# A change to a kernel

A Trainium2 kernel in raw Bass. Each change is traced through the code before it is run; then its result is given, and at the end why.

## The inputs

From the reference program:

~~~python
D_MODEL = 2048
BATCH = 1
SEQ = 256
DEPTH = 1
A_HEADS = 16
A_KV_HEADS = 4
A_HEAD_DIM = 64
A_GROUP = A_HEADS // A_KV_HEADS
WINDOW = 128
A_BLOCK = 128
A_Q_WIDTH = A_HEADS * A_HEAD_DIM
A_KV_WIDTH = A_KV_HEADS * A_HEAD_DIM
N_BUCKETS = 32
MAX_DISTANCE = 128
B_HEADS = 4
B_KEY_DIM = 128
B_VAL_DIM = 256
B_QK_WIDTH = B_HEADS * B_KEY_DIM
B_V_WIDTH = B_HEADS * B_VAL_DIM
B_GATE_RANK = 16
B_GATE_TAU = 16.0
B_CHUNK = 64
D_FF = -(-(8 * D_MODEL) // (3 * 256)) * 256
EPS = 1e-6
NEG_INF = -1e30
IN_SPLITS = (A_Q_WIDTH, A_KV_WIDTH, A_KV_WIDTH,
             B_QK_WIDTH, B_QK_WIDTH, B_V_WIDTH, B_GATE_RANK, B_V_WIDTH,
             D_MODEL, D_MODEL)
IN_WIDTH = sum(IN_SPLITS)
CHUNK = 64
Q_BLOCK = 128
ROPE_THETA = 500000.0
N_MEM = 256
MLA_HEADS = 8
MLA_NOPE = 128
MLA_ROPE = 64
MLA_V = 128
MLA_Q_LORA = 512
MLA_KV_LORA = 256
DSA_HEADS = 8
DSA_HEAD_DIM = 128
DSA_ROT = DSA_HEAD_DIM // 4
IDX_HEADS = 16
IDX_DIM = 64
IDX_ROT = IDX_DIM // 4
TOPK_MAX = 256
X_HEADS = 4
def setup_inputs(seed=0):
    out = dict(first_inputs(seed))
    for name, value in second_inputs(seed + 1).items():
        if name != "x":
            out[name + "_2"] = value
    return out
def setup_inputs(seed=0):
    import zlib
    import numpy as np
    out = dict(_drawn_inputs(seed))
    spreads = {}
    factors = {'sinks': 4.952,
     'gla_norm_g': 3.458,
     'g_cq_2': 8.0,
     'g_ckv_2': 8.0,
     'g_cross_2': 8.0,
     'g_mem_2': 8.0,
     'g_mlp_2': 9.563,
     'g_final_2': 7.934}
    for name, (base, spread) in spreads.items():
        noise = np.random.default_rng([zlib.crc32(name.encode()), seed]).standard_normal(out[name].shape)
        drawn = base * np.exp(spread * noise) if base else spread * noise
        out[name] = __import__('jax').numpy.asarray(drawn.astype(out[name].dtype))
    for name, factor in factors.items():
        out[name] = (out[name] * factor).astype(out[name].dtype)
    return out
~~~

## The kernel

This version passes the check below. Parts that the changes do not touch are left out, as marked.

~~~python
from contextlib import ExitStack
import numpy as np
import concourse.bass as bass
from concourse import mybir
F32 = mybir.dt.float32
F32R = mybir.dt.float32r
I32 = mybir.dt.int32
ALU = mybir.AluOpType
ACT = mybir.ActivationFunctionType
X = mybir.AxisListType.X
P = 128
SEQ, D = 256, 2048
NT = SEQ // P
DC = D // P
# ... lines 15 to 18 left out
CK = 2
COLS = 512
LINE = P
A_HEADS, A_KV, A_DIM = 16, 4, 64
G_HEADS, G_KEY, G_VAL, G_RANK, CHUNK = 4, 128, 256, 16, 64
MID = P // 2
M_HEADS, M_NOPE, M_ROPE, M_VAL = 8, 128, 64, 128
S_HEADS, S_DIM, S_ROT = 8, 128, 32
# ... lines 27 to 30 left out
PI_BELOW = float(np.nextafter(np.float32(np.pi), np.float32(0)))
ROUND = 1.5 * 2.0 ** 23
C_HEADS, C_DIM = 4, 128
D_FF1, D_FF2 = 5632, 8192
# ... lines 35 to 46 stand in the diff
    plain = (0, 4, 5, 6, 7)
    for x in PLAN:
        if x == "S":
            s += 1
# ... lines 51 to 64 left out
IN1_GB = IN1_GA + D
# ... lines 66 to 83 left out
    half = M_ROPE // 2
# ... lines 85 to 96 left out
TRANSPOSES = {
# ... lines 98 to 146 left out
def attention_slots(kind):
    a, n = GROUP0[kind], NGROUPS[kind]
    slots = []
    for j in range(n + 2):
# ... lines 151 to 153 left out
        if 0 <= j - 2 < n:
            slot.append(("output", a + j - 2))
        slots.append(slot)
    return slots
# ... lines 158 to 171 stand in the diff
        if x == "S":
            assert min(k) >= 1 and max(k) < len(plain)
            at = [n for n, y in enumerate(out) if y[0] in ("tile", "seven")]
            out[at[-1]:at[-1]] = [("half", h, q, group) for h in range(2)]
            i = at[-2] + (out[at[-2]][0] == "seven")
            out[i:i] = [("summed", sum(y[0] == "tile" for y in out[i:]), q, group)]
            out.append(("seven", b[0], b[1], q, group))
            q += 1
            continue
        j = int(x)
        out.append(("tile", dict(b[1], ahead=1) if j and k[0] < len(plain) else b[j], plain[k[j]]))
        k[j] += 1
# ... lines 184 to 191 stand in the diff
    return out, [("shared", c0, p, group) for p in range(part, 4)]
# ... lines 193 to 205 stand in the diff
def pieces_of_norm(n, j, ts=(0, 1)):
    return [s for t in ts for s in (("ssq", n, j, t), ("gained", n, j, t))]
def after_tiles(steps, placed):
    return [x for s in steps for x in [s] + (placed.get(s[2], []) if s[0] == "tile" else [])]
def into_norm(n, blocks, turns):
    out = []
    for j, b in enumerate(blocks):
        if b is None:
            continue
        steps = [("tile", b, k) for k in range(tiles_in(b))] + [("evac", b, (0, 1))]
        out += after_tiles(steps, {k: both(f"u{i}") for (jj, k), i in turns.items() if jj == j}) + pieces_of_norm(n, j)
    return out
def out_of_norm(n, first, whole=None):
    tiles = [("tile", first, k) for k in range(whole or tiles_in(first))]
# ... lines 220 to 225 stand in the diff
    T = lambda j, t: ("T", f"x{j}", t)
    ssq = lambda n, j: [("ssq", n, j, t) for t in range(NT)]
    roots = lambda n: [("rstd", n, t) for t in range(NT)]
    first = w(0, 512, "qkva", 0, {0: "x0a", 1: "x0b", 2: "x1", 4: "x2", 6: "x3"})
    part = lambda k, t: ("part", first[0][1], k, t)
# ... lines 231 to 239 stand in the diff
    for c0, n, skip in ((0, 384, G_RANK), (384, 320, 0), (704, 320, 0)):
# ... lines 241 to 248 stand in the diff
    slots += [[("state", h)] for h in (0, 2)]
# ... lines 250 to 274 stand in the diff
        one, rest = block_pair(w, k0, 24, 0, needs, turn, DOWN["plans"][0], g[0], {4 - i: both(x) for i, x in enumerate(last[::-1])})
        two, left_over = block_pair(w, k0, 24, 1024, (), turn, DOWN["plans"][1], g[1], {1 + i: [x] for i, x in enumerate(rest)})
# ... lines 277 to 283 stand in the diff
    g = group_of(REST_GLU, 0, 4, 20)
    norms = [pieces_of_norm(3, j) for j in range(4)]
    one, rest = block_pair("w_ffn_down", 24, 20, 0, hidden_needs("glu5", 5), 4, REST_GLU["plans"][0], g, {4: both("glu5")})
# ... lines 287 to 293 left out
    dense = []
# ... lines 295 to 298 left out
    dense = []
# ... lines 300 to 307 left out
    slots = [[], [], []] + [both(f"iq{j}") for j in range(2)] + [both("ik")]
# ... lines 309 to 314 left out
    dense = []
    for j in range(4):
        dense += block_steps("w_out_2", 0, 8, 512 * j, 512, "xT", 0, "add", 512 * j, () if j else ("a0", "a1"))
    slots = [both("sq0") + both("sk0")] + [both("sq1") + both("sk1")] + attention_slots("S") + [both("s0"), both("s1")]
    S += weave(dense, slots, 1)
    S += [("gain", 5)]
    steps = into_norm(5, [make_block("w_out_2", 8, 8, 512 * j, 512, "xT", 8, "add", 512 * j, () if j else ("s0", "s1"))
                          for j in range(4)], {(2, 1): 0, (2, 3): 1, (3, 2): 2})
# ... lines 323 to 335 left out
    early = dict(o[1], ahead=1)
    S += [("tile", o[0], 0), ("output", g + 2), ("output", g + 3), ("part", early, 0, 0), ("T", "co1", 0), ("part", early, 0, 1), ("lead",)]
    S += [("T", "co1", 1), ("tile", o[0], 1), ("evac", o[0], (0, 1))] + pieces_of_norm(6, 0)
# ... lines 339 to 348 left out
    one, rest = block_pair("w_down_2", 48, 16, 0, (None, None, "relu3", "relu4"), 8, REST_RELU["plans"][0], g,
# ... lines 350 to 353 left out
    last = make_block("w_down_2", 48, 16, 1536, 512, "hT", 0, "add", 1536, (), 8)
# ... lines 355 to 360 left out
def hidden_needs(name, n):
    return (None,) * (n - 1) + (name,)
UNIT_STEPS = ("T", "probs_T", "bias_row", "gate_z", "gate_sum", "gate_decay", "state", "gla_att",
# ... lines 364 to 370 stand in the diff
        at = dict(c, nth=seen.get(kind, 0))
        seen[kind] = at["nth"] + 1
        if kind in ("tile", "part"):
# ... lines 374 to 380 left out
            at["last"] = k == tiles_in(b) - 1
            c["lead"] += kind == "tile"
# ... lines 383 to 389 left out
            at["summed"] = held.get(at["tile"] - RING)
        elif kind == "lead":
            c["lead"] += 1
        elif kind in ("x_split", "h_split"):
# ... lines 394 to 404 left out
                    at["summed", h] = held.get(c["tile"] - RING)
# ... lines 406 to 417 left out
                s[1]["clear"] = c["tile"]
# ... lines 419 to 424 left out
        elif kind == "sums_back":
            c["back"] += 1
        elif kind == "x_sums":
# ... lines 428 to 433 stand in the diff
            c["block"] += 1 in s[2]
            c["hidden"] += 2 * (what == "relu2")
        elif kind == "ssq":
# ... lines 437 to 446 left out
        elif kind in ("rstd", "c_root", "gla_root"):
# ... lines 448 to 454 left out
        elif kind in UNIT_STEPS:
# ... lines 456 to 461 left out
            if kind == "T":
                if TRANSPOSES[s[1]][0] == "u":
                    j = TRANSPOSES[s[1]][1] // 512
                    at["gained"] = wrote.get(("gained", j, s[2]))
                    at["norm"] = wrote["norm"]
                wrote[s[1], s[2]] = c["unit"]
# ... lines 468 to 474 stand in the diff
            n = s[2] - 1 if kind == "swiglu_up" else s[2] // 2 - 1
            assert c["unit"] % 2 == 0 and (kind == "relu2_up" or c["block"] % 2 == 0), s
            per = 2 if kind == "swiglu_up" else 4
            assert c["lead"] == c["tile"] + LEAD
# ... lines 479 to 498 left out
def build(nc, t_in, out):
    SCHEDULE, TILES, LAST_UNIT, SHAPES, LANDED, SEVENTHS = schedule()
    ctx = ExitStack()
    with ctx:
        def sem(name):
            return ctx.enter_context(nc.semaphore(name))
# ... lines 505 to 514 left out
        stat = put("stat", [P, 128])
        sums = put("sums", [P, 9, NT, 4])
# ... lines 517 to 523 left out
        xT = (put("xT_hi", [P, DC, SEQ], F32R), put("xT_lo", [P, DC, SEQ], F32R))
# ... lines 525 to 527 left out
        K = 1024
        def arena(name, shape, at, dt=F32):
            return put(name, shape, dt, at=ARENA + int(at * K))
        unwanted = arena("unwanted", [P, 512], 104.5, mybir.dt.bfloat16)
        sigB = put("sigB", [P, NT, D], at=X0)
# ... lines 533 to 536 left out
        qkva = arena("qkva", [P, NT, 1536], 24)
# ... lines 538 to 565 left out
        hT = (arena("hT_hi", [P, 24, SEQ], 0, F32R), arena("hT_lo", [P, 24, SEQ], 24, F32R))
# ... lines 567 to 570 left out
        b_sum = arena("b_sum", [P, 4, COLS], 72)
# ... lines 572 to 576 left out
        N, M = max(DOWN["n"]), max(REST_GLU["n"] + REST_RELU["n"])
        h_sum_hi = arena("h_sum_hi", [P, 4, N, P], 48, F32R)
        h_sum_lo = arena("h_sum_lo", [P, 4, N, P], 48 + 2 * N, F32R)
        shared = arena("shared", [P, 2, COLS], 104)
        h_whole = arena("h_whole", [P, 2 * N, SEQ], 72)
        h_sum = arena("h_sum", [P, 4, N, P], 96 - 2 * N)
        HOME = {NEAR: dict(b_sum=b_sum, b_hi=b_sum_hi, b_lo=b_sum_lo, raw=s_raw, whole=h_whole, sum=h_sum, hi=h_sum_hi, lo=h_sum_lo,
                           shared=shared)}
        far = lambda name, shape, at, dt=F32: put(name, shape, dt, at=XT0 + at * K)
        HOME[FAR] = dict(b_sum=far("b_sum_far", [P, 4, COLS], 0), b_hi=far("b_sum_far_hi", [P, 4, COLS], 8, F32R),
                         b_lo=far("b_sum_far_lo", [P, 4, COLS], 16, F32R), raw=far("s_raw_far", [P, 2, CK, COLS], 24),
# ... lines 588 to 593 stand in the diff
        idx = arena("idx", [P, NT, 1104], 0)
        iqT = (arena("iqT_hi", [P, I_HEADS // 2, SEQ], 9, F32R), arena("iqT_lo", [P, I_HEADS // 2, SEQ], 17, F32R))
        ikT = (arena("ikT_hi", [P, 1, 2, SEQ], 59.25, F32R), arena("ikT_lo", [P, 1, 2, SEQ], 61.25, F32R))
        mqT = arena("mqT", [P, M_HEADS, SEQ], 0)
# ... lines 598 to 623 left out
        ckv = arena("ckv", [P, 2, NT, 512], 0)
# ... lines 625 to 629 left out
        acc = [[ctx.enter_context(nc.psum_tensor(f"acc{p}{t}", [P, 512], F32)) for t in range(NT)] for p in range(2)]
        bank = [ctx.enter_context(nc.psum_tensor(f"unit{i}", [P, 512], F32)) for i in range(2)]
        psS = ctx.enter_context(nc.psum_tensor("psS", [P, 2, 256], F32))
        psO = ctx.enter_context(nc.psum_tensor("psO", [P, 2, 256], F32))
# ... lines 634 to 641 left out
        acc_free = [[sem(f"acc{p}{t}_free") for t in range(NT)] for p in range(2)]
        unit_done = sem("unit_done")
        unit_hi = sem("unit_hi")
# ... lines 645 to 656 left out
        x_in, x_again_in = [None] + [sem(f"x_in{j}") for j in range(1, 4)], sem("x_again_in")
# ... lines 658 to 664 left out
        squares = sem("squares")
        gained = sem("gained")
# ... lines 667 to 672 left out
        la_ready = sem("la_ready")
        decay_exp = sem("decay_exp")
        gq_ready, gk_ready = sem("gq_ready"), sem("gk_ready")
        obg_tanh = sem("obg_tanh")
# ... lines 677 to 682 stand in the diff
        sums_kept, sums_back, shared_added = sem("sums_kept"), sem("sums_back"), sem("shared_added")
        b_summed, b_hi_split = sem("b_summed"), sem("b_hi_split")
        b_lo_split, shared_read, seven_done = sem("b_lo_split"), sem("shared_read"), sem("seven_done")
        angles_ready, trig_ready = sem("angles_ready"), sem("trig_ready")
# ... lines 687 to 691 left out
        def acc_ready(eng, b, t, last_tile):
            if t == 0:
                eng.wait_ge(acc0_done, b + 1)
            else:
                eng.wait_ge(tile_done, last_tile + 1)
        def block_read(eng, b, t):
            eng.wait_ge(acc_free[b % 2][t], b // 2 + 1)
# ... lines 699 to 708 left out
        def over_rms(norm, t):
            if norm is None:
                return 1.0
            c = 13 + 2 * t if norm == 4 else 4 * norm + t
            return stat[:, c:c + 1]
# ... lines 714 to 717 left out
        for s, at in SCHEDULE:
            if s[0] == "evac":
                BLOCK[s[1]["evac"], s[1]["arg"]] = at["block"]
        BUF = dict(qkva=qkva, gla=gla, glow=glow, idx=idx, c=c_sb, mq=mq, mkv=mkv, dsa=dsa, cqo=cqo)
        SRC = dict(x=x_sb, mem=mem_u, qkva=qkva, gla=gla, glow=glow, merged=sigA, idx=idx, c=c_sb, mout=mout, dsa=dsa, cqo=cqo)
        LHS = dict(memT=memT, xT=xT, yT=yT, cT=cT, coT=coT, hT=hT, aqT=aqT, iqT=iqT, mrT=mrT, akT=akT, ikT=ikT, krT=krT)
        DST = dict(glowT=glowT, gqT=gqT, gkT=gkT, mqT=mqT, mkT=mkT, sqT=sqT, skT=skT, ckT=ckT, cqT=cqT)
        SRC.update(hb0=hb[:, 0], hb1=hb[:, 1])
# ... lines 726 to 755 left out
        def attention(kind):
            if kind == "A":
                return s1, p1, pT1, A_DIM ** -0.5, A_DIM
            scale = {"M": (M_NOPE + M_ROPE) ** -0.5, "S": S_DIM ** -0.5, "C": C_DIM ** -0.5}[kind]
# ... lines 760 to 773 left out
        def left(b, nth, t):
            what, arg, n, ac = b["evac"], b["arg"], b["n"], acc[nth % 2][t]
            to = BUF[what][:, t, arg:arg + n]
            if what == "qkva" and arg < A_HEADS * A_DIM:
                return [(to.rearrange("p (r g d) -> p g r d", r=4, g=2), ac[:].rearrange("p (g r d) -> p g r d", r=4, g=2))]
            if what == "mq":
                heads = ac[:, 0:n].rearrange("p (i d) -> p i d", i=2)
# ... lines 781 to 786 stand in the diff
        def turned(name, bk, w, n):
            v = bank[bk][0:w, 0:n * P].rearrange("p (c q) -> p c q", q=P)
            return v[:, :, ::-1] if name[:2] in ("aq", "ya") else v
# ... lines 790 to 823 left out
        block = ctx.enter_context(nc.Block())
# ... lines 825 to 860 left out
                            sp.wait_ge(tile_done, group["clear"])
# ... lines 862 to 896 left out
        def _(pool):
            steps = [0]
            def after(ins):
                steps[0] += 1
                ins.then_inc(pool_step, 1)
                pool.wait_ge(pool_step, steps[0])
# ... lines 903 to 934 left out
            def input_sums(src, l0, n, total, to):
                for j in range(0, 2 * n, 2):
                    ins = pool.tensor_tensor(total[:, j:j + 2, :], src[0][:, l0 + j:l0 + j + 2, :].bitcast(F32),
                                             src[1][:, l0 + j:l0 + j + 2, :].bitcast(F32), ALU.add)
                after(ins)
                v, to = total[:, 0:2 * n], to[:, :, 0:n]
                v = v.rearrange("p (i c) (t q) -> p c t i q", c=2, q=P)
                pool.tensor_tensor(to[:, 3], v[:, 0, 0], v[:, 0, 1], ALU.subtract)
                after(pool.tensor_tensor(to[:, 0], v[:, 0, 1], v[:, 1, 1], ALU.add))
                after(pool.tensor_tensor(to[:, 1], to[:, 0], v[:, 0, 0], ALU.subtract))
                pool.tensor_tensor(to[:, 2], v[:, 1, 0], to[:, 1], ALU.subtract).then_inc(x_summed, 1)
            def b_sums(T, m0, p0, q, r):
                k, m = SEVEN_AT[q], 2 * (m0 + q)
                B = seven_weights(q)
# ... lines 949 to 952 left out
            for s, at in SCHEDULE:
# ... lines 954 to 1000 left out
                elif s[0] == "bias_row":
# ... lines 1002 to 1004 left out
                    for i in range(BIAS_PIECES):
                        h = i * BIAS_HEADS
                        pool.wait_ge(tile_done, at["tile"] + 2 + 4 * i)
                        pool.dma_start(bias[:, h:h + BIAS_HEADS, :],
                                       bass.AP(tensor=keep_bias, offset=h * C_BIASW,
                                               ap=[[1, P], [C_BIASW, BIAS_HEADS], [1, SEQ]])).then_inc(bias_in[i], 16)
# ... lines 1011 to 1020 left out
                    for t in range(NT):
                        pool.tensor_tensor(gla[:, t, 512:1024], gla[:, t, 512:1024], enb[:, t, :], ALU.mult).then_inc(
                            gk_ready, 1)
# ... lines 1024 to 1030 stand in the diff
                    t = s[1]
                    for arg in (0, 384, 704):
                        block_read(pool, BLOCK["obg", arg], t)
                    v = obg[:, t, :].rearrange("p (h v) -> p h v", h=G_HEADS)
# ... lines 1035 to 1037 left out
                elif s[0] == "evac" and s[1]["evac"] == "merge":
                    j = s[1]["arg"] // 512
                    for t in range(NT):
# ... lines 1041 to 1043 left out
                        pool.tensor_tensor(sigA[:, t, c], sigA[:, t, c], sigB[:, t, c], ALU.add).then_inc(
# ... lines 1045 to 1058 left out
                elif s[0] == "x_split":
                    pool.wait_ge(a_lo_split, at["sums"] + 1)
                    for i, v in enumerate((a_sum_hi, a_sum_lo)):
                        pool.dma_start(keep_sums[i], v[:].bitcast(F32).rearrange("p j i q -> p (j i q)")).then_inc(sums_kept, 16)
                elif s[0] == "h_sums":
                    _, group, units = s
# ... lines 1065 to 1072 stand in the diff
                        pool.dma_start(v[:].bitcast(F32).rearrange("p j i q -> p (j i q)"), keep_sums[i]).then_inc(sums_back, 16)
                elif s[0] == "summed" and s[3]["sums"] == "pool":
                    m, home = 2 * at["seven"], HOME[s[3]["home"]]
                    group_landed(pool, s, at)
                    pool.wait_ge(b_lo_split, m + 2)
                    pool.wait_ge(x_summed, at["sums"])
                    if s[2] == 0 and s[3]["clear"]:
                        pool.wait_ge(tile_done, s[3]["clear"])
                    B = group_weights(s, at)
                    pool.tensor_tensor(home["b_sum"][:, 0:2], B[:, 2:4], B[:, 0:4:2], ALU.subtract).then_inc(b_summed, 1)
                elif s[0] in ("swiglu_up", "relu2_up"):
                    _, n = loop_of(s)
                    pool.wait_ge(unit_done, at["unit"])
# ... lines 1086 to 1110 left out
        def _(act):
# ... lines 1112 to 1138 left out
            def loop_lead(T, p0, pos, r):
# ... lines 1140 to 1142 left out
                act.activation(w_hi[:, i % RING, c], src[:, c], ACT.Copy).then_inc(hi_split, 1)
            for s, at in SCHEDULE:
                U, B = at["unit"], at["block"]
                if s[0] == "lead" or s[0] == "tile":
# ... lines 1147 to 1150 left out
                elif s[0] == "half":
                    h, m, home = s[1], at["seven"], HOME[s[3]["home"]]
                    act.wait_ge(b_summed, 2 * m + h + 1)
                    if h == 0:
                        act.wait_ge(seven_done, m + 1)
                        act.wait_ge(a_lo_split, at["sums"])
                    act.activation(home["b_hi"][:, 2 * h:2 * h + 2], home["b_sum"][:, 2 * h:2 * h + 2], ACT.Copy).then_inc(b_hi_split, 1)
                elif s[0] == "shared" and s[2] == 0:
                    to = HOME[s[3]["home"]]["shared"]
                    act.wait_ge(seven_done, at["seven"] + 1)
# ... lines 1161 to 1166 stand in the diff
                elif s[0] == "h_split":
                    home, v = HOME[s[1]["home"]], slice(0, s[1]["summed"])
                    act.wait_ge(x_summed, at["sums"] + 1)
                    act.activation(home["hi"][:, :, v], home["sum"][:, :, v], ACT.Copy).then_inc(a_hi_split, 1)
                elif s[0] == "scaled" and s[2] < 2:
                    _, n, j, t = s
                    c = slice(512 * j, 512 * j + 512)
                    act.wait_ge(rstd_ready, at["root"] + 1)
                    act.wait_ge(gained, at["gained"] + 1)
                    act.activation(u[:, t, c], u[:, t, c], ACT.Copy, scale=stat[:, 4 * n + t:4 * n + t + 1]).then_inc(
                        result_ready[0], 1)
                elif s[0] == "gain_T":
                    act.wait_ge(gain_turned, 1)
                    act.activation(gain_T[:], psO[:, 0, 0:DC], ACT.Copy).then_inc(gain_T_ready, 1)
# ... lines 1181 to 1200 left out
                elif s[0] == "T":
# ... lines 1202 to 1218 left out
                    elif mode == "act":
                        act.wait_ge(unit_done, U + 1)
                        scale = G_KEY ** -0.5 if name == "gq" else 1.0
                        act.activation(DST[dst][0:w, i0:i0 + n, t * P:(t + 1) * P], turned(name, U % 2, w, n),
                                       ACT.Copy, scale=scale).then_inc(unit_free[U % 2], 1)
                elif s[0] == "evac":
# ... lines 1225 to 1231 stand in the diff
                            acc_free[b % 2][0], 1)
                    elif what in BUF and 0 in s[2]:
                        acc_ready(act, b, 0, last)
# ... lines 1235 to 1237 left out
                        ins.then_inc(acc_free[b % 2][0], 1)
                    elif what == "obg":
                        skip = G_RANK if arg == 0 else 0
                        for t in range(NT):
# ... lines 1242 to 1245 left out
                            act.activation(obg[:, t, arg:arg + n - skip], ac[t][:, skip:n], ACT.Tanh,
                                           scale=stat[:, 6 + t:7 + t]).then_inc(
                                obg_tanh, 1)
                    elif what in ("silu", "relu2"):
                        for t in range(NT):
                            acc_ready(act, b, t, last)
                            norm_known(act, s[1]["norm"], at["root"])
                            act.activation(sil[:, t, :] if what == "silu" else hb[:, arg, t, :], ac[t][:],
                                           ACT.Silu if what == "silu" else ACT.Relu,
                                           scale=over_rms(s[1]["norm"], t)).then_inc(acc_free[b % 2][t], 1)
# ... lines 1256 to 1381 left out
        def _(pe):
# ... lines 1383 to 1399 left out
            def seven_products(i, m, group, lhs, l0, sums_, halves, B, units, first, last, r):
                x = lambda t, c: [v[:, l0 + c, t * P:(t + 1) * P] for v in lhs]
                a = lambda j: [v[:, j] for v in sums_]
                w = lambda c, b: [v[:, (i + b) % RING, c, :] for v in (w_hi, w_lo)]
                s = lambda j: [v[:, j, :] for v in halves]
                flat = lambda v: v[:].rearrange("p i k -> p (i k)")
                def product(out_, left_, right, start=None):
                    for n, (l, k) in enumerate(((0, 0), (1, 0), (0, 1))):
                        ins = pe.matmul(out_, left_[l], right[k], start=bool(start) and n == 0, stop=start is not None and last and n == 2,
                                        skip_group_check=True)
                    return ins
                pe.wait_ge(lo_split, i + 1 + r * 16)
                product(acc[B % 2][0][:], x(0, 1), w(1, 0))
                if first:
                    pe.wait_ge(shared_read, group + 1 + r)
                product(flat(psS), x(0, 0), w(0, 0), first).then_inc(tile_done, 1)
                pe.wait_ge(lo_split, i + 2 + r * 16)
                product(acc[(B + 1) % 2][0][:], a(2), w(1, 1)).then_inc(tile_done, 1)
                pe.wait_ge(b_lo_split, 2 * m + 3 + r * (2 * SEVENS))
                product(flat(psO), a(0), s(0), first)
                pe.wait_ge(b_lo_split, 2 * m + 4 + r * (2 * SEVENS))
                product(acc[B % 2][1][:], x(1, 1), s(3))
                if first:
                    for t in range(NT):
                        pe.wait_ge(unit_free[t], units[0] - t * units[2] + r * units[1])
                product(bank[0][:], a(3), s(1), first)
                product(bank[1][:], a(1), s(2), first).then_inc(seven_done, 1)
# ... lines 1427 to 1497 left out
            for s, at in SCHEDULE:
                U, B = at["unit"], at["block"]
                if s[0] in UNIT_STEPS:
                    bank_free(U)
                    ps = bank[U % 2]
                    if at["shared"]:
                        pe.wait_ge(shared_read, at["shared"] + 1)
                if s[0] == "seven":
# ... lines 1506 to 1512 stand in the diff
                    if at["need"] is not None:
                        units_read(pe, at["need"])
                    if at["tile"] == 0:
# ... lines 1516 to 1531 left out
                               min(CK, b["kc"] - CK * k), b["n"], k == 0, at["last"], ts=(0, 1) if s[0] == "tile" else s[3:])
# ... lines 1533 to 1696 left out
        def _(dve):
            steps = [0]
            def after(ins):
                steps[0] += 1
                ins.then_inc(dve_step, 1)
                dve.wait_ge(dve_step, steps[0])
# ... lines 1703 to 1740 left out
            for s, at in SCHEDULE:
                U, B = at["unit"], at["block"]
                if s[0] == "lead" or s[0] == "tile":
# ... lines 1744 to 1793 left out
                elif s[0] == "T":
# ... lines 1795 to 1806 left out
                    elif mode == "gain":
                        dve.wait_ge(unit_hi, at["split"] + 1)
# ... lines 1809 to 1819 left out
                        dve.tensor_copy(DST[dst][0:w, i0:i0 + n, t * P:(t + 1) * P], turned(name, U % 2, w, n)).then_inc(
                            unit_free[U % 2], 1)
                elif s[0] == "evac":
# ... lines 1823 to 1829 stand in the diff
                            acc_free[b % 2][1], 1)
                    elif what in BUF and 1 in s[2]:
                        acc_ready(dve, b, 1, last)
                        norm_known(dve, s[1]["norm"], at["root"])
                        for to, src in left(s[1], b, 1):
                            ins = dve.tensor_scalar(to, src, over_rms(s[1]["norm"], 1), None, ALU.mult)
                        ins.then_inc(acc_free[b % 2][1], 1)
                    elif what == "obg":
                        skip = G_RANK if arg == 0 else 0
                        for t in range(NT):
                            dve.wait_ge(obg_tanh, 2 * (b - BLOCK["obg", 0]) + t + 1)
                            v = obg[:, t, arg:arg + n - skip]
                            dve.scalar_tensor_tensor(out=v, in0=v, scalar=1.0, in1=ac[t][:, skip:n], op0=ALU.add,
                                                     op1=ALU.mult).then_inc(acc_free[b % 2][t], 1)
# ... lines 1844 to 1875 left out
                elif s[0] == "summed":
                    m, sum_ = at["seven"], HOME[s[3]["home"]]["b_sum"]
                    B = group_weights(s, at)
                    if s[3]["sums"] == "dve":
                        group_landed(dve, s, at)
                        dve.wait_ge(x_summed, at["sums"])
                        dve.wait_ge(b_lo_split, 2 * m + 2)
                        if s[2] == 0 and s[3]["clear"]:
                            dve.wait_ge(tile_done, s[3]["clear"])
# ... lines 1885 to 1888 left out
                elif s[0] == "half":
                    h, m, home = s[1], at["seven"], HOME[s[3]["home"]]
                    v, sum_ = slice(2 * h, 2 * h + 2), home["b_sum"]
                    dve.wait_ge(b_hi_split, 2 * m + h + 1)
                    dve.tensor_tensor(home["b_lo"][:, v], sum_[:, v], home["b_hi"][:, v].bitcast(F32), ALU.subtract).then_inc(b_lo_split, 1)
                elif s[0] == "shared":
                    _, c0, part, group = s
                    to = HOME[group["home"]]["shared"]
                    x_ = lambda b, t: x_sb[:, t, c0 + 512 * b:c0 + 512 * b + 512]
                    p5 = psO[:].rearrange("p i k -> p (i k)")
# ... lines 1899 to 1904 stand in the diff
                        dve.tensor_tensor(to[:, 0], to[:, 1], p6, ALU.add)
                        after(dve.tensor_tensor(to[:, 1], to[:, 1], p5, ALU.add))
                    else:
                        for t in range(NT):
                            block_read(dve, at["block"] - 1, t)
                        if part == 2:
                            dve.tensor_tensor(x_(0, 1), x_(0, 1), to[:, 0], ALU.add)
                            dve.tensor_tensor(to[:, 0], to[:, 0], p5, ALU.add).then_inc(shared_read, 1)
                            after(dve.tensor_tensor(x_(1, 0), x_(1, 0), to[:, 1], ALU.add))
                            dve.wait_ge(shared_read, at["group"] + 1)
# ... lines 1915 to 1920 stand in the diff
                elif s[0] == "h_split":
                    home, v = HOME[s[1]["home"]], slice(0, s[1]["summed"])
                    dve.wait_ge(a_hi_split, at["sums"] + 1)
                    dve.tensor_tensor(home["lo"][:, :, v], home["sum"][:, :, v], home["hi"][:, :, v].bitcast(F32),
                                      ALU.subtract).then_inc(a_lo_split, 1)
                elif s[0] == "scores":
                    g = s[1]
                    kind, t, h, nk = GROUPS[g]
                    sb_, _, _, scale, _ = attention(kind)
# ... lines 1930 to 2159 left out
~~~

## The check

Each version is built for the chip and then run in the instruction-level simulator with its race detector on. The run must end, and the outputs must be finite and agree with the reference within bounds. A version can fail by a data race, a semaphore race, a deadlock, NaN or inf, wrong values, a read of memory that it has not written, or a refusal by the build. The simulator fills memory that was never written with NaN and refuses most reads of bytes that still belong to an earlier tile.

## Change 1, to the kernel above

~~~diff
--- before.py
+++ after.py
@@ -35,12 +35,15 @@
 PLAN = "001S010S11S01"
 SEVENS = 3
 OWN_PLACE = (0, 2)
-NEAR, FAR = "near", "far"
-def sevens(n, plans, home=NEAR, ring=((), ()), sums="pool"):
-    return dict(n=n, plans=plans, home=home, ring=ring, sums=sums)
+NEAR, FAR, START, EARLY = "near", "far", "start", "early"
+def sevens(n, plans, home=NEAR, ring=((), ()), sums="pool", lhs="hT"):
+    return dict(n=n, plans=plans, home=home, ring=ring, sums=sums, lhs=lhs)
 DOWN = sevens((4, 4), ("00101101S01S01S01S01", "0010S101S010S10S1101"), ring=((1, 3), (1, 3)), sums="dve")
 REST_GLU = sevens((3,), ("00101101S01S01S01",), home=FAR, ring=((1,),), sums="dve")
 REST_RELU = sevens((2,), ("00110101S01S01",), home=FAR, ring=((1,),), sums="dve")
+QKV = sevens((3,), ("01S01S01S0011",), home=START, ring=((0, 1, 2),), sums="dve", lhs="xT")
+SIG_B = sevens((3,), ("01S01S01S0011",), home=EARLY, ring=((0, 1, 2),), sums="dve", lhs="xT")
+OUT = sevens((3, 2), ("01S01S01S0011", "01S01S00001111"), home=EARLY, ring=((0, 1, 2), (0, 1)), sums="dve", lhs="xT")
 FETCHES = (0, 1, 2, 3, 4, 5, 8, 6, 7, 9, 10, 11, 12, 13, 14, 15)
 def pair_tiles():
     k, s, out = [0, 0], 0, []
@@ -158,14 +161,19 @@
 NORM_OF = {"w_k_cross_2": 0, "w_v_cross_2": 0, "w_in": 1, "w_ffn_gate": 2, "w_ffn_up": 2, "w_in_2": 4, "w_q_cross_2": 5,
            "w_up_2": 6}
 def make_block(w, k0, kc, c0, n, lhs, l0, evac, arg=0, needs=(), turn=0):
-    return dict(w=w, k0=k0, kc=kc, c0=c0, n=n, lhs=lhs, l0=l0, evac=evac, arg=arg, needs=needs, norm=NORM_OF.get(w), ahead=0, turn=turn)
+    return dict(w=w, k0=k0, kc=kc, c0=c0, n=n, lhs=lhs, l0=l0, evac=evac, arg=arg, needs=needs, norm=NORM_OF.get(w), ahead=0, turn=turn,
+                own=False)
 def tiles_in(b):
     return -(-b["kc"] // CK)
 def block_steps(*args, **kw):
     b = make_block(*args, **kw)
     return [("tile", b, k) for k in range(tiles_in(b))] + [("evac", b, (0, 1))]
-def block_pair(w, k0, kc, c0, needs, turn, plan, group, between={}):
-    b = [make_block(w, k0, kc, c0 + 512 * j, 512, "hT", 0, "add", c0 + 512 * j, needs, turn) for j in range(2)]
+def block_pair(w, k0, kc, c0, needs, turn, plan, group, between={}, to=None):
+    what, arg = to or ("add", c0)
+    b = [make_block(w, k0, kc, c0 + 512 * j, 512, group["lhs"], 0, what, arg + 512 * j, needs, turn) for j in range(2)]
+    if to:
+        for x in b:
+            x["own"] = True
     plain = [k for k in range(kc // CK) if not 1 <= k <= group["n"]]
     k, q, out, part, tiles = [0, 0], 0, [], 0, 0
     for x in plan:
@@ -184,8 +192,8 @@
         out += between.get(tiles, ())
         tiles += 1
         if q == group["n"] and part < 4:
-            out.append(("shared", c0, part, group))
-            part += 1
+            out.append(("shared_to", b[0], b[1], group) if to else ("shared", c0, part, group))
+            part += 4 if to else 1
         if k[j] == len(plain):
             out.append(("evac", b[j], (0, 1)))
     assert k == [len(plain)] * 2 and q == group["n"], (plan, k, q)
@@ -193,13 +201,14 @@
 def both(name):
     return [("T", name, t) for t in range(NT)]
 def weave(dense, slots, every):
-    out, slots, n = [], list(slots), 0
+    out, slots, n, given = [], list(slots), 0, 0
     for s in dense:
         out.append(s)
         if s[0] == "tile":
             n += 1
-            if n % every == 0 and slots:
+            if n >= every * (given + 1) and slots:
                 out += slots.pop(0)
+                given += 1
     for s in slots:
         out += s
     return out
@@ -220,6 +229,15 @@
     return after_tiles(tiles, {0: [("rstd", n, 0), ("rstd", n, 1)], 2: both("u3")}) + (
         [] if whole else [("evac", first, (0, 1))])
 U_NEEDS = ("u0", "u1", "u2", "u3")
+def group_of(plan, half, turn, kc):
+    first = (CK + turn) % kc
+    assert first + CK * max(plan["n"]) <= kc
+    return dict(n=plan["n"][half], summed=max(plan["n"]), l0=first, home=plan["home"], ring=plan["ring"][half], sums=plan["sums"],
+                lhs=plan["lhs"], clear=None)
+def with_sums(steps, group, units):
+    first = [i for i, s in enumerate(steps) if s[0] == "summed"][0]
+    i = [n for n, s in enumerate(steps[:first]) if s[0] == "tile"][-1]
+    return [("h_sums", group, units)] + steps[:i] + [("h_split", group)] + steps[i:]
 def schedule():
     S = []
     w = lambda c0, n, evac, arg=0, needs=(): block_steps("w_in", 0, DC, c0, n, "xT", 0, evac, arg, needs)
@@ -231,9 +249,11 @@
     S += [("warm", 0), ("gain_T",), T("0a", 0), ("lead",), ("warm", 1), T("0a", 1), ("lead",), part(0, 0), part(0, 1)]
     S += [T("0b", 0), T("0b", 1), ("lead",), part(1, 0), T(1, 0), part(1, 1), T(1, 1), ("lead",)]
     S += [part(2, 0), T(2, 0), part(2, 1), T(2, 1), ("lead",), ("lead",)]
-    S += weave(first[3:], [[T(3, 0)] + ssq(1, 0), [T(3, 1)] + ssq(1, 1), ssq(1, 2), ssq(1, 3) + roots(1)], 1)
+    g = group_of(QKV, 0, 0, DC)
+    S += weave(first[3:], [[T(3, 0)] + ssq(1, 0), [T(3, 1)] + ssq(1, 1) + [("h_sums", g, 0)], ssq(1, 2), ssq(1, 3) + roots(1),
+                           [("h_split", g)]], 1)
     S += [("half_rms",)]
-    S += weave(w(512, 512, "qkva", 512), [[], [], [("bias_row",)]], 1) + w(1024, 512, "qkva", 1024)
+    S += block_pair("w_in", 0, DC, 512, (), 0, QKV["plans"][0], g, {1: [("bias_row",)]}, ("qkva", 512))[0]
     dense = []
     for j in range(4):
         dense += w(1536 + 512 * j, 512, "gla", 512 * j)
@@ -241,8 +261,6 @@
         dense += w(IN1_OBG + c0 - skip, n + skip, "obg", c0)
     for j in range(4):
         dense += w(IN1_GA + 512 * j, 512, "sigA", 512 * j)
-    for j in range(4):
-        dense += w(IN1_GB + 512 * j, 512, "sigB", 512 * j)
     slots = [both(f"aq{j}") for j in range(2)] + [both("ak")] + attention_slots("A")
     slots += [both("glow"), [("gate_z", 0), ("gate_z", 1)], [], [("gate_log",)], [], [("gate_sum", 0)], [("gate_sum", 1)],
               [("gate_decay",)], both("gq"), [("gate_keys",)], both("gk")]
@@ -250,25 +268,27 @@
     slots += [[("gla_att", t), ("gla_gain", t)] for t in range(NT)]
     slots += [[("gla_out", 0, 0)], [("gla_out", 0, 2)], [("gla_squares", 0), ("gla_out", 1, 0)], [("gla_root", 0), ("gla_out", 1, 2)]]
     slots += [[("gla_norm", 0), ("gla_squares", 1)], [("gla_root", 1)], [("gla_norm", 1)]]
-    slots += [both("ya0"), both("ya1"), both("yb0"), both("yb1")]
-    S += weave(dense, slots, 2)
+    slots += [both("ya0") + both("ya1"), both("yb0") + both("yb1")]
+    g = group_of(SIG_B, 0, 0, DC)
+    turns = [i for i, s in enumerate(dense) if s[0] == "tile"]
+    half = turns[7 * 8]
+    woven = weave(dense[:half], slots[:28], 2) + weave(dense[half:], slots[28:] + [[("h_sums", g, 0)]], 1.55)
+    last = [i for i, s in enumerate(woven) if s[0] == "tile"][-1]
+    S += woven[:last] + [("h_split", g)] + woven[last:]
+    for j in range(2):
+        S += block_pair("w_in", 0, DC, IN1_GB + 1024 * j, (), 0, SIG_B["plans"][0], g, {}, ("sigB", 1024 * j))[0]
+    g = [group_of(OUT, half, 0, DC) for half in range(2)]
     for j in range(4):
         S += block_steps("w_proj_a", 0, 8, 512 * j, 512, "yT", 0, "gate_a", 512 * j, ("ya0", "ya1") if not j else ())
         S += weave(block_steps("w_proj_b", 0, 8, 512 * j, 512, "yT", 8, "merge", 512 * j, ("yb0", "yb1") if not j else ()),
-                   [[], both(f"merged{j - 1}")] if j else [], 1)
+                   [[("h_sums", g[0], 0)] if j == 3 else [], both(f"merged{j - 1}")] if j else [], 1)
     S += [("load_x",), ("gain", 2)]
     merged = tuple(f"merged{j}" for j in range(4))
-    blocks = [make_block("w_out", 0, DC, 512 * j, 512, "xT", 0, "add", 512 * j, () if j else merged) for j in range(4)]
-    sums_ = into_norm(2, blocks, {(3, 2): 0, (3, 4): 1, (3, 6): 2})
-    S += sums_[:3] + both("merged3") + sums_[3:]
-    def group_of(plan, half, turn, kc):
-        first = (CK + turn) % kc
-        assert first + CK * max(plan["n"]) <= kc
-        return dict(n=plan["n"][half], summed=max(plan["n"]), l0=first, home=plan["home"], ring=plan["ring"][half], sums=plan["sums"], clear=None)
-    def with_sums(steps, group, units):
-        first = [i for i, s in enumerate(steps) if s[0] == "summed"][0]
-        i = [n for n, s in enumerate(steps[:first]) if s[0] == "tile"][-1]
-        return [("h_sums", group, units)] + steps[:i] + [("h_split", group)] + steps[i:]
+    one, rest = block_pair("w_out", 0, DC, 0, merged, 0, OUT["plans"][0], g[0], {0: [("h_split", g[0])], 3: both("merged3")})
+    two, more = block_pair("w_out", 0, DC, 1024, (), 0, OUT["plans"][1], g[1],
+                           {1: rest + pieces_of_norm(2, 0), 3: pieces_of_norm(2, 1), 8: both("u0"), 10: both("u1")})
+    assert not more
+    S += one + two + pieces_of_norm(2, 2) + pieces_of_norm(2, 3)
     def down(w, k0, turn, units, more, *last):
         needs = (None,) * (6 - len(last)) + last
         g = [group_of(DOWN, half, turn, 24) for half in range(2)]
@@ -277,7 +297,8 @@
         return with_sums(one, g[0], units) + two + left_over + [("sums_back",)] * more
     gate = lambda j, needs=(): ("w_ffn_gate", 0, DC, 512 * j, 512, "xT", 0, "silu", 0, needs)
     up = lambda j: block_steps("w_ffn_up", 0, DC, 512 * j, 512, "xT", 0, "glu", 0)
-    S += out_of_norm(2, make_block(*gate(0, U_NEEDS)))
+    first = make_block(*gate(0, U_NEEDS))
+    S += after_tiles([("tile", first, k) for k in range(8)], {0: roots(2), 1: both("u2"), 2: both("u3")}) + [("evac", first, (0, 1))]
     S += [("x_sums",)] + weave(up(0), [[], [("angles",)], [], [], [("x_split",)]], 1) + [("swiglu_up", 0, 6)]
     S += down("w_ffn_down", 0, 0, 4, True, "glu6")
     S += [("swiglu_up", 5, 6, "apart"), ("gain", 3), ("gain", 4)]
@@ -364,7 +385,7 @@
               "gla_out", "idx")
 def number(steps):
     out, shapes, wrote, seen, apart, sevenths, held = [], {}, {}, {}, set(), {}, {}
-    c = dict(tile=0, lead=0, block=0, unit=0, split=0, hidden=0, seven=0, places=0, group=0, added=0, kept=0, back=0, after=2, relus=0, silus=0, sums=0, squares=0, root=0, gained=0)
+    c = dict(tile=0, lead=0, block=0, unit=0, split=0, hidden=0, seven=0, places=0, group=0, added=0, kept=0, back=0, after=2, relus=0, silus=0, sums=0, squares=0, root=0, gained=0, owned=0)
     ahead = 0
     for s in steps:
         kind = s[0]
@@ -428,6 +449,8 @@
             at["x_split"] = max(wrote[f"u{j}", 1] for j in range(2))
         elif kind == "evac":
             what = s[1]["evac"]
+            at["group"] = c["group"]
+            c["owned"] += 2 * s[1]["own"]
             at["root"] = wrote.get(("root", 1))
             for t in s[2]:
                 wrote[what, s[1]["arg"], t] = c["block"]
@@ -468,7 +491,7 @@
                 if s[1] == "u3":
                     wrote[f"u3 of {wrote['norm']}"] = c["unit"]
                 c["split"] += TRANSPOSES[s[1]][6] in ("split", "gain", "halves")
-            at["shared"] = c["group"] if c["after"] < 2 else None
+            at["shared"] = c["group"] if c["after"] < 2 and c["group"] else None
             c["after"] += 1
             c["unit"] += 1
         elif kind in ("swiglu_up", "relu2_up"):
@@ -588,6 +611,14 @@
                          hi=arena("h_sum_far_hi", [P, 4, M, P], 48, F32R), lo=arena("h_sum_far_lo", [P, 4, M, P], 54, F32R),
                          whole=arena("h_whole_far", [P, 2 * M, SEQ], 60), sum=arena("h_sum_far", [P, 4, M, P], 66),
                          shared=arena("shared_far", [P, 2, COLS], 88))
+        HOME[START] = dict(b_sum=arena("b_sum_start", [P, 4, COLS], 68), b_hi=arena("b_sum_start_hi", [P, 4, COLS], 76, F32R),
+                           b_lo=arena("b_sum_start_lo", [P, 4, COLS], 84, F32R), hi=arena("x_sum_start_hi", [P, 4, 3, P], 36, F32R),
+                           lo=arena("x_sum_start_lo", [P, 4, 3, P], 42, F32R), whole=arena("x_whole_start", [P, 6, SEQ], 84),
+                           sum=arena("x_sum_start", [P, 4, 3, P], 90))
+        HOME[EARLY] = dict(b_sum=arena("b_sum_early", [P, 4, COLS], 16), b_hi=arena("b_sum_early_hi", [P, 4, COLS], 24, F32R),
+                           b_lo=arena("b_sum_early_lo", [P, 4, COLS], 32, F32R), hi=arena("x_sum_early_hi", [P, 4, 3, P], 40, F32R),
+                           lo=arena("x_sum_early_lo", [P, 4, 3, P], 46, F32R), whole=arena("x_whole_early", [P, 6, SEQ], 84),
+                           sum=arena("x_sum_early", [P, 4, 3, P], 90), shared=arena("shared_early", [P, 2, COLS], 52))
         u = arena("u", [P, NT, D], 64)
         gain = arena("gain", [P, D], 96)
         gain4 = arena("gain4", [P, D], 80)
@@ -677,6 +708,7 @@
         head_squares = sem("head_squares")
         obg_gained, ob_ready = sem("obg_gained"), sem("ob_ready")
         sig_ready, merged_ready = sem("sig_ready"), sem("merged_ready")
+        own_added, sig_b_tanh = sem("own_added"), sem("sig_b_tanh")
         h2_ready = sem("h2_ready")
         silu_done, relu_done, p1_copied = sem("silu_done"), sem("relu_done"), sem("p1_copied")
         x_summed, a_hi_split, a_lo_split = sem("x_summed"), sem("a_hi_split"), sem("a_lo_split")
@@ -781,6 +813,15 @@
                 return [(to[:, 0:256].rearrange("p (i d) -> p i d", i=2), heads[:, :, 0:M_NOPE]),
                         (to[:, 256:384].rearrange("p (i d) -> p i d", i=2), heads[:, :, M_NOPE:])]
             return [(to, ac[:, 0:n])]
+        def own_view(b, t):
+            to = sigB[:, t, b["arg"]:b["arg"] + 512] if b["evac"] == "sigB" else qkva[:, t, b["arg"]:b["arg"] + 512]
+            if b["evac"] == "qkva" and b["arg"] < A_HEADS * A_DIM:
+                return to.rearrange("p (r g d) -> p g r d", r=4, g=2)
+            return by_heads(to) if b["evac"] == "qkva" else to
+        def by_heads(v):
+            return v.rearrange("p (g r d) -> p g r d", g=2, r=4)
+        def like(b, v):
+            return by_heads(v) if b["evac"] == "qkva" else v
         def outputs(kind, t, h, dv):
             to = {"A": qkva, "M": mout, "S": dsa, "C": cqo}[kind]
             return to[:, t, 0:NHEADS[kind] * dv].rearrange("p (i v) -> p i v", v=dv)[:, two_heads(kind, h), :]
@@ -1024,7 +1065,10 @@
                 elif s[0] == "evac" and s[1]["evac"] in ("sigA", "sigB"):
                     buf, col = (sigA if s[1]["evac"] == "sigA" else sigB), s[1]["arg"]
                     for t in range(NT):
-                        block_read(pool, at["block"], t)
+                        if s[1]["own"]:
+                            pool.wait_ge(sig_b_tanh, 2 * (col // 512) + t + 1)
+                        else:
+                            block_read(pool, at["block"], t)
                         v = buf[:, t, col:col + 512]
                         pool.tensor_scalar(v, v, 0.5, 0.5, ALU.mult, ALU.add).then_inc(sig_ready, 1)
                 elif s[0] == "gla_gain":
@@ -1065,8 +1109,9 @@
                     home = HOME[group["home"]]
                     units_read(pool, at["unit"] - 1 - units)
                     pool.wait_ge(seven_done, at["seven"] + 1)
-                    pool.wait_ge(sums_kept, 32 * at["kept"])
-                    input_sums(hT, group["l0"], group["summed"], home["whole"], home["sum"])
+                    if at["kept"]:
+                        pool.wait_ge(sums_kept, 32 * at["kept"])
+                    input_sums(LHS[group["lhs"]], group["l0"], group["summed"], home["whole"], home["sum"])
                 elif s[0] == "sums_back":
                     pool.wait_ge(seven_done, at["seven"] + 1)
                     for i, v in enumerate((a_sum_hi, a_sum_lo)):
@@ -1161,6 +1206,9 @@
                     if at["added"]:
                         act.wait_ge(shared_added, at["added"])
                     act.activation(to[:, 0], psS[:].rearrange("p i k -> p (i k)"), ACT.Copy).then_inc(p1_copied, 1)
+                elif s[0] == "shared_to":
+                    act.wait_ge(seven_done, at["seven"] + 1)
+                    act.activation(own_view(s[1], 0), like(s[1], psS[:].rearrange("p i k -> p (i k)")), ACT.Copy).then_inc(p1_copied, 1)
                 elif s[0] == "x_split":
                     act.wait_ge(x_summed, at["sums"] + 1)
                     act.activation(a_sum_hi[:], a_sum[:], ACT.Copy).then_inc(a_hi_split, 1)
@@ -1225,7 +1273,15 @@
                     b, what, arg, n = B, s[1]["evac"], s[1]["arg"], s[1]["n"]
                     last = at["tile"] - 1
                     ac = acc[b % 2]
-                    if what == "ckv":
+                    if s[1]["own"]:
+                        for t in range(NT):
+                            v = own_view(s[1], t)
+                            act.wait_ge(own_added, at["owned"] + t + 1)
+                            if what == "sigB":
+                                act.activation(v, v, ACT.Tanh, scale=stat[:, 6 + t:7 + t]).then_inc(sig_b_tanh, 1)
+                            else:
+                                act.activation(v, v, ACT.Copy, scale=over_rms(s[1]["norm"], t)).then_inc(acc_free[b % 2][t], 1)
+                    elif what == "ckv":
                         acc_ready(act, b, 0, last)
                         norm_known(act, 0, at["root"])
                         act.activation(ckv[:, arg // 512, 0, arg % 512:arg % 512 + n], ac[0][:, 0:n], ACT.Copy, scale=over_rms(0, 0)).then_inc(
@@ -1506,7 +1562,7 @@
                     q, group = s[3], s[4]
                     home = HOME[group["home"]]
                     pe.wait_ge(a_lo_split, at["sums"])
-                    seven_products(at["tile"], at["seven"], at["group"], hT, group["l0"] + CK * q, [v[:, :, q] for v in (home["hi"], home["lo"])],
+                    seven_products(at["tile"], at["seven"], at["group"], LHS[group["lhs"]], group["l0"] + CK * q, [v[:, :, q] for v in (home["hi"], home["lo"])],
                                    (home["b_hi"], home["b_lo"]), B, ((U + 1) // 2, 0, U % 2), q == 0, q == group["n"] - 1, 0)
                 elif s[0] in ("tile", "part"):
                     b, k = s[1], s[2]
@@ -1823,7 +1879,16 @@
                     b, what, arg, n = B, s[1]["evac"], s[1]["arg"], s[1]["n"]
                     last = at["tile"] - 1
                     ac = acc[b % 2]
-                    if what == "ckv":
+                    if s[1]["own"]:
+                        dve.wait_ge(shared_read, at["group"] + 1)
+                        for t in range(NT):
+                            acc_ready(dve, b, t, last)
+                            v = own_view(s[1], t)
+                            ins = dve.tensor_tensor(v, v, like(s[1], ac[t][:]), ALU.add).then_inc(own_added, 1)
+                            if what == "sigB":
+                                dve.wait_ge(own_added, at["owned"] + t + 1)
+                                dve.sem_inc(acc_free[b % 2][t], 1)
+                    elif what == "ckv":
                         acc_ready(dve, b, 1, last)
                         norm_known(dve, 0, at["root"])
                         dve.tensor_scalar(ckv[:, arg // 512, 1, arg % 512:arg % 512 + n], ac[1][:, 0:n], over_rms(0, 1), None, ALU.mult).then_inc(
@@ -1899,6 +1964,8 @@
                     p6, p7 = bank[0][:], bank[1][:]
                     if part == 0:
                         dve.wait_ge(p1_copied, at["group"])
+                        if group["home"] == EARLY and c0 == 0:
+                            dve.wait_ge(x_again_in, 16)
                         dve.tensor_tensor(x_(0, 0), x_(0, 0), to[:, 0], ALU.add)
                         after(dve.tensor_tensor(to[:, 1], to[:, 0], p7, ALU.add))
                     elif part == 1:
@@ -1915,6 +1982,14 @@
                         else:
                             dve.tensor_tensor(x_(1, 1), x_(1, 1), to[:, 0], ALU.add).then_inc(shared_added, 1)
                             dve.wait_ge(shared_added, at["added"] + 1)
+                elif s[0] == "shared_to":
+                    v = lambda b, t: own_view(s[1 + b], t)
+                    p5, p6, p7 = (like(s[1], x) for x in (psO[:].rearrange("p i k -> p (i k)"), bank[0][:], bank[1][:]))
+                    dve.wait_ge(p1_copied, at["group"])
+                    after(dve.tensor_tensor(v(1, 1), v(0, 0), p7, ALU.add))
+                    dve.tensor_tensor(v(0, 1), v(1, 1), p6, ALU.add)
+                    after(dve.tensor_tensor(v(1, 0), v(1, 1), p5, ALU.add))
+                    dve.tensor_tensor(v(1, 1), v(0, 1), p5, ALU.add).then_inc(shared_read, 1)
                 elif s[0] == "x_split":
                     dve.wait_ge(a_hi_split, at["sums"] + 1)
                     dve.tensor_tensor(a_sum_lo[:], a_sum[:], a_sum_hi[:].bitcast(F32), ALU.subtract).then_inc(a_lo_split, 1)
~~~

### Trace

1. Hunks in order.
- Plans QKV, SIG_B and OUT, homes START and EARLY, and a `lhs` field.
- `make_block` gains `own`; `block_pair` takes `group["lhs"]` and `to`, and can emit `shared_to`.
- `weave` accepts a fractional `every`.
- `group_of` and `with_sums` move to module level.
- Schedule: qkva 512/1024, sigB and w_out become block pairs with seven-product groups. `h_sums`, `h_split`, transposes and norm pieces are re-placed.
- `number`: `owned`, `group` at evac, `at["shared"]` guard.
- HOME buffers at arena 16-56, 36-48, 68-96.
- Semaphores `own_added`, `sig_b_tanh`; views `own_view`, `by_heads`, `like`.
- Pool: the sigB wait, the `kept` guard, LHS choice. Act: `shared_to`, own evac. PE: LHS choice. DVE: own evac, `x_again_in` wait, `shared_to`.

2. Do the plans count out? "01S01S01S0011" has five 0s, five 1s and three S. With kc=16 there are 8 tiles, and `plain` drops 1..3, leaving [0,4,5,6,7]. "01S01S00001111" has six of each and two S, with `plain` [0,3,4,5,6,7]. The closing assert holds. Each pair still counts 5+5+6 = 16 or 12+4 = 16 tiles, so tile numbers downstream are unmoved.

3. Does `shared_to` compute the same four corners as `shared`? Old: (0,0)=P1, (0,1)=P1+p7+p6, (1,0)=P1+p7+p5, (1,1)=P1+p7+p6+p5. New: `v(1,1)` = P1+p7, `v(0,1)` adds p6, `v(1,0)` adds p5, then `v(1,1)` = `v(0,1)`+p5. They are identical. Each `tensor_tensor` has one PSUM input, which the Trainium skill's PSUM page allows. The read-after-write of `v(1,1)` is fenced by `after(...)`.

4. Do the head permutations agree? Column 512 is below 1024, so block 512 uses `"p (r g d) -> p g r d"`, as `left` does; block 1024 uses plain `by_heads`. Sources are indexed (g, r, d) in column order in both. Consistent.

5. Own evacs: `at["owned"]` is copied before `c["owned"] += 2`, so evac 0 waits 1 and 2, evac 1 waits 3 and 4. DVE increments once per t. For sigB, DVE does `sem_inc(acc_free...)` after waiting on the add; for qkva, Act does it after scaling. That is one increment per bank either way. Pool's `2 * (col // 512) + t + 1` follows evac order 0, 512, 1024, 1536, as plan "…0011" finishes b[0] first.

6. Act scales qkva without `norm_known`. The evac of block 0 on the same queue already calls it with the norm-1 root, so the scale is known.

7. START's `b_lo` (84-92) overlaps `whole` and `sum` (84-96). `half` 0 on Act waits `a_lo_split, at["sums"]`, and `h_split` precedes QKV, so the sums have been consumed. What else lies at 68-96 is in lines left out.

8. SIG_B's `b_hi_early` (24-32) covers qkva. `h_sums` is the last slot, after ya and yb; its `units_read(pool, ...)` leads through `x_summed` and `a_lo_split` to the write. Ordered.

9. Units inside groups. `seven_products` accumulates into `bank[0]` and `bank[1]` over all q of a group: `product(bank[0][:], a(3), s(1), first)` starts only when q == 0. Only `if first:` waits `unit_free`. Every T also writes one of them: `ps = bank[U % 2]`. So no unit step may stand between the first and last seven of a group. Is that true of each `between`?

10. QKV `{1: [("bias_row",)]}`: the entry is added after tile index 1, and the first S follows, so the unit precedes the group. OUT's second pair, keys 8 and 10: tiles 0,1,S,2,3,S,4..11; both come after the last seven. b[1] has by then done k=0,3,4 (key 8) and also 5,6 (key 10), so u0 and u1 overwrite chunks 0-7 of xT after their readers. Sound.

11. OUT's first pair: `{0: [("h_split", g[0])], 3: both("merged3")}`. By hand, S does `continue` and does not move `tiles`. Char '0' gives index 0 and then h_split; '1' gives index 1; S is seven q=0. Next, '0' gives index 2, '1' gives index 3 and then T merged3 for t=0 and t=1; S is seven q=1. Later S insertions go before earlier tiles and do not move T past a seven. Thus both transposes lie between sevens 0 and 1.

12. Does anything protect the partial sums? Seven 0 left p6 and p7 in the two banks. T for t=0 and t=1 takes consecutive units, hence both banks. `bank_free(U)` looks to earlier units, and `at["shared"]` concerns a finished group; neither saves the contents. The transposes overwrite the partial sums. The values of w_out columns 0-1023 would be wrong.

13. Is seven 1's write to the banks at least ordered after Act and DVE read the transposes? Its waits: `a_lo_split` (h_split, earlier), `lo_split` for weights split ahead, `b_lo_split` 2m+3 and 2m+4. The halves giving those stand before tile index 3, hence before T in the DVE and Act streams. `shared_read` and `unit_free` are under `if first`, false for q=1. `at["need"]` belongs to tile steps. So no printed wait joins the readers of `bank` to seven 1's matmuls. The PSUM page says engines on one bank and quadrant must be kept apart; here a PE write meets an Act or DVE read with nothing between.

14. SIG_B passes `{}`, so it has no units inside. In OUT, part 0 of `shared` waits `x_again_in`, and the later parts follow on DVE; no fault there. The initial counts of `seven_done`, `shared_read` and `b_lo_split` are in lines left out.

15. Weighing: merged3 in the middle of the first w_out group is the fault, independent of timing. The unordered bank access between PE and the transposes' readers is met during the run, under the race detector; the corrupted sums would show only at the final comparison. The forecast is a data race on the unit banks, with wrong values as the second possibility.

Verdict before the run: it fails with a data race (chance of passing: 4 in 100).

### Result

The version failed with a data race.

~~~text
PsumBankConflict: PSUM bank conflict (core 0): PE WRITE(unit0) and the earlier Activation READ(unit0) both use PSUM bank 4, partitions 0-31, and nothing orders them: the earlier instruction is Activation instruction #384 and engine PE is only synchronized with Activation instructions through #382.
Prior Instruction I-3789 : ACT Activation wait:S[unit_done]>=67 out=[dt.float32r@xT_hi_57_set+3072:[[4096, 128], [256, 4], [1, 128]]] in=[dt.float32@unit0_set:[[512, 128], [1, 512]], 0, 1, 0] func=ActivationFunctionType.Copy  update:S[unit_hi]++1
Current Instruction I-10264 :  PE Matmult out=[dt.float32@unit0_set:[[512, 128], [1, 512]]] in=[dt.float32r@b_sum_early_hi_130_set+512:[[2048, 128], [1, 512]], dt.float32r@x_sum_early_hi_132_set+1280:[[1536, 128], [1, 128]]] start_tensor_calc=False stop_tensor_calc=False tile_size=(128, 128) tile_position=(0, 0) 
~~~

## Trying a fix

Steps 11 to 13 found it. The `PE WRITE(unit0)` takes `x_sum_early_hi` at +1280, 3 * 384 + 128, so it is `a(3)` of seven 1. The `Activation READ(unit0)`, instruction #384, writes `xT_hi` at +3072, chunk 12, so it serves merged3, t=0; PE is synchronized only through #382.

~~~diff
--- before.py
+++ after.py
@@ -285,5 +285,5 @@
     S += [("load_x",), ("gain", 2)]
     merged = tuple(f"merged{j}" for j in range(4))
-    one, rest = block_pair("w_out", 0, DC, 0, merged, 0, OUT["plans"][0], g[0], {0: [("h_split", g[0])], 3: both("merged3")})
+    one, rest = block_pair("w_out", 0, DC, 0, merged, 0, OUT["plans"][0], g[0], {0: [("h_split", g[0])], 1: both("merged3")})
     two, more = block_pair("w_out", 0, DC, 1024, (), 0, OUT["plans"][1], g[1],
                            {1: rest + pieces_of_norm(2, 0), 3: pieces_of_norm(2, 1), 8: both("u0"), 10: both("u1")})
~~~

Key 1 puts both transposes after tile index 1 and before seven 0. That seven is first in its group, so it waits `unit_free` for both banks, and no unit step stands between the sevens. Chunks 12 to 15 are first read by k=6 at tile index 6, so merged3 remains early enough. No count changes. The remaining risk is a later fault: the `shared` parts around the evacuations, the early buffers, or u0 and u1 in the second pair. Chance of passing: 72 in 100.

The patched version passed the check.

The run confirms that both transposes can stand ahead of seven 0 and that no second fault follows in the simulator; the patched version was not run on a chip. The patch cures the fault: one key moves and no wait is added. It gives up seven 0 and two plain tiles of distance between merge 3 and its transposes. Key 0, beside `h_split`, would also come before the first seven, but costs one tile more.

## Why change 1 failed

The rule is the PSUM page's in the Trainium skill: two engines must not use one bank and quadrant at once. A chip is harmed: overlap raises `PSUM_COLLISION`, and whatever the timing, PE's own order overwrites the partial sums (not run).

Before the change `w_out` had plain tiles, whose sums lay in `acc`, so merged3 met no open group in the unit banks. The `REST_GLU` pair was safe by placement: `{4: both("glu5")}` falls before the first S of "00101101S01S01S01".

The trace in hindsight. The forecast was right. Step 11 decided it by running the plan by hand, and step 13 found the missing wait; both hold.

Step 12 is too wide: "The values of w_out columns 0-1023 would be wrong". By step 3 the corner (0,0), columns 0-511 of t=0, takes P1 alone, which lies in `psS`, so it escapes; the other three corners take p7.

Step 6 rests on a left-out line, since the Act branch's `norm_known` is not printed. Step 12 rests partly on `bank_free`, whose body is left out, and step 8 on `units_read`. Step 7 ends falsely: not all of "What else lies at 68-96" is left out, since `u` at 64, `b_sum` and `h_whole` at 72 and `gain4` at 80 are printed.

The wrong sums were named as a second possibility. They come from the same placement, so the patched version lacks them.

To carry over. When a group accumulates in banks that other steps also use, and waits for them only at its first member, expand the schedule string by hand and check that no such step falls between the group's first and last member.
